# A change to a kernel

A Trainium2 kernel in raw Bass. Each change is traced through the code before it is run; then its result is given, and at the end why.

## The inputs

From the reference program:

~~~python
D_MODEL = 1024
BATCH = 1
SEQ = 512
DEPTH = 1
N_MIXERS = 2
N_ATTN_LAYERS = (DEPTH + N_MIXERS - 1) // N_MIXERS
N_FOURIER_LAYERS = DEPTH // N_MIXERS
N_DIFF_HEADS = 8
DIFF_HEAD_DIM = D_MODEL // N_DIFF_HEADS // 2
DIFF_V_DIM = 2 * DIFF_HEAD_DIM
Q_BLOCK = 128
N_FOURIER_GROUPS = 4
FOURIER_GROUP_DIM = D_MODEL // N_FOURIER_GROUPS
N_EXPERT_GROUPS = 4
EXPERTS_PER_GROUP = 4
N_EXPERTS = N_EXPERT_GROUPS * EXPERTS_PER_GROUP
EXPERT_TOP_K = 2
D_EXPERT = D_MODEL // 2
N_ADA = 6
ADA_INIT_SCALE = 0.5
EPS = 1e-6
DEPTH_2 = 2
N_ATTN_HEADS = 8
HEAD_DIM = D_MODEL // 16
ATTN_DIM = N_ATTN_HEADS * HEAD_DIM
FORGET_BIAS_MEAN = 3.0
POOL_WINDOWS = (2, 4, 8, 16)
N_POOL_GROUPS = len(POOL_WINDOWS)
POOL_GROUP_DIM = D_MODEL // 8
POOL_DIM = N_POOL_GROUPS * POOL_GROUP_DIM
EVEN_IN_DIM = 3 * ATTN_DIM + N_ATTN_HEADS + POOL_DIM
EVEN_MIX_DIM = ATTN_DIM + POOL_DIM
CONV_DIM = D_MODEL
CONV_WIDTH = 31
D_FF = 2816
FFN_CONV_WIDTH = 3
N_EVEN = (DEPTH_2 + 1) // 2
def setup_inputs(seed=0):
    out = dict(first_inputs(seed))
    for name, value in second_inputs(seed + 1).items():
        if name != "x":
            out[name + "_2"] = value
    return out
def setup_inputs(seed=0):
    import zlib
    import numpy as np
    out = dict(_drawn_inputs(seed))
    spreads = {}
    factors = {'norm_mix': 5.969,
     'norm_ffn': 4.306,
     'attn_lam_q1': 200.0,
     'attn_lam_k1': 53.16,
     'attn_lam_q2': 8.0,
     'attn_lam_k2': 8.0,
     'attn_subln': 6.316,
     'router_group_b': 8.0,
     'router_expert_b': 8.0,
     'even_q_norm_g_2': 6.118,
     'even_k_norm_g_2': 4.964,
     'odd_dw_b_2': 3.254,
     'odd_ln_b_2': 6.627,
     'ffn_conv_b_2': 3.172}
    for name, (base, spread) in spreads.items():
        noise = np.random.default_rng([zlib.crc32(name.encode()), seed]).standard_normal(out[name].shape)
        drawn = base * np.exp(spread * noise) if base else spread * noise
        out[name] = __import__('jax').numpy.asarray(drawn.astype(out[name].dtype))
    for name, factor in factors.items():
        out[name] = (out[name] * factor).astype(out[name].dtype)
    return out
~~~

## The kernel

This version passes the check below. Parts that the changes do not touch are left out, as marked.

~~~python
from contextlib import ExitStack
import concourse.bass as bass
from concourse import mybir
F32 = mybir.dt.float32
F32R = mybir.dt.float32r
I32 = mybir.dt.int32
U32 = mybir.dt.uint32
ALU = mybir.AluOpType
ACT = mybir.ActivationFunctionType
AX = mybir.AxisListType
P = 128
T = 512
NT = T // P
D = 1024
KC = D // P
H = 8
DH = 64
NE = 16
NG = 4
FE = 512
FEC = FE // P
FF = 2816
FC = FF // P
WIN = (2, 4, 8, 16)
TAPS = 31
SLOTS = 4
AHEAD = 2
RING = 12
PARTS_M = 6
AHEAD_M = 4
# ... lines 31 to 36 stand in the diff
A_GROUPS = 32 // SLOTS
STREAM_B = 180
POOL_TAPS = 9
SHIFTS = 4
GROUPS = P // 32
PE_SETS = 3
NEXT_SETS = 5
LAST_SETS = 6
DVE_TAPS = TAPS - POOL_TAPS - SHIFTS * PE_SETS
LAST_TAPS = TAPS - SHIFTS * LAST_SETS
SPLIT_AT = (4, 6)
LO_AT = (4, 7)
ON_FRESH = (3, 5, 7, 9)
CONV_I = 24
LAM_INIT = 0.2
Q2, K2, U2, OUT2 = 4, 5, 6, 16
# ... lines 53 to 58 left out
class Cols:
    def __init__(self, widths):
        self.at, self.n = {}, 0
        for name, w in widths:
            self.at[name] = (self.n, w)
            self.n += w
    def __getitem__(self, name):
        a, w = self.at[name]
# ... lines 67 to 75 left out
class Stream:
    def __init__(self, sem, name, src, raw, hi, lo, loaded=None, before=0):
        self.src, self.raw, self.hi, self.lo = src, raw, hi, lo
        self.loaded = [sem(f"{name}_loaded{s}") for s in range(SLOTS)] if loaded is None else loaded
        self.before = before
# ... lines 81 to 83 left out
    def load(self, sp, i, c, src_i=None):
        s = c % SLOTS
        j = i if src_i is None else src_i
        src = self.src[j:j + 1, s] if isinstance(j, int) else self.src[bass.ds(j, 1), s]
        sp.wait_ge(self.lo_done, i * SLOTS + (c + 1))
        sp.dma_start(self.raw[:, s, :], src).then_inc(self.loaded[s], 16)
# ... lines 90 to 106 left out
class ExpertStream:
    def __init__(self, sem, src, ring, hi, lo, loaded):
        self.src, self.ring, self.hi, self.lo = src, ring, hi, lo
# ... lines 110 to 113 left out
    def load(self, sp, base, i, c):
        sp.wait_ge(self.lo_done, base + (c + 1))
        src = self.src[i:i + 1, c] if isinstance(i, int) else self.src[bass.ds(i, 1), c]
        sp.dma_start(self.ring[:, c], src).then_inc(self.loaded[c][0], 16)
    def split_hi(self, act, base, lap, c):
        loaded, before = self.loaded[c % RING]
# ... lines 120 to 132 left out
def build(nc, a, out):
    ctx = ExitStack()
    with ctx:
# ... lines 136 to 149 left out
        tmp = sb("tmp", [P, 4, T])
# ... lines 151 to 156 left out
        at_p = tmp
# ... lines 158 to 191 left out
        with ExitStack() as st:
# ... lines 193 to 197 left out
            win_tmp = sb("win_tmp", [P, 16 + T], stack=st)
# ... lines 199 to 215 left out
        with ExitStack() as st:
# ... lines 217 to 222 left out
            prod = sb("prod", [P, 4, T], stack=st)
            sig = sb("sig", [P, 2, T], stack=st)
            part = sb("part", [P, 2, T], stack=st)
            shifted = sb("shifted", [P, 2, GROUPS, SHIFTS * (LAST_SETS - 1) + T], stack=st)
            glu = sb("glu", [P, 2, TAPS - 1 + T], stack=st)
            taps_w = sb("taps_w", [P, 32 + GROUPS * (PE_SETS * (KC - 2) + NEXT_SETS + LAST_SETS)], stack=st)
        with ExitStack() as st:
# ... lines 230 to 264 left out
            shift_read, shift_rows = e_x[1], e_y[1]
            std_of = tmp[:, 0].rearrange("p (t c) -> p t c", t=NT)
            router_c = e_y0[:, 10 * (NG + NE):11 * (NG + NE)]
            r_tok = e_y0[:, 12 * (NG + NE):12 * (NG + NE) + NT]
            gain_diag = [(e_silu, e_hid)[k // 4][:, k % 4 * P:(k % 4 + 1) * P] for k in range(KC)]
            wr_part = e_y0[:, 0:KC * (NG + NE)].rearrange("p (k n) -> p k n", k=KC)
            wr_sum = e_y0[:, KC * (NG + NE):(KC + 1) * (NG + NE)]
        h_dram = nc.dram_tensor("h_dram", (T, D), F32, kind="Internal").ap()
        s_dram = nc.dram_tensor("s_dram", (1, D), F32, kind="Internal").ap()
        y_dram = nc.dram_tensor("y_dram", (2 * T, D), F32, kind="Internal").ap()
        c_dram = nc.dram_tensor("c_dram", (H, T), F32, kind="Internal").ap()
        ps = ctx.enter_context(nc.psum_tensor("ps", [P, 8, T], F32))
        SSQ, RB = 7, 6
        def o_bank(h):
            return SSQ if h < 5 or h == H - 1 else h - 5
        def s_bank(g):
# ... lines 281 to 286 stand in the diff
            return g // 8, g % 2, g % 8 // 2
        def turned_at(t):
            return (0, 2, 4, 0)[t]
        R_AT = 2 * P
        LAM_AT = T - 2
        STEPS = NT * H
        CARRY = STEPS - 6
        V_MM = 2 * NT - 1
        EARLY = CONST["pick"].stop
        LATE_STEPS = 20
        def C(name, i=0, w=None):
            s = CONST[name]
            return const[:, s] if w is None else const[:, s.start + i:s.start + i + w]
        def PR(name, i=0, w=None):
            s = PARAM[name]
            return param[:, s] if w is None else param[:, s.start + i:s.start + i + w]
        def PR_at(name, i, per=1, off=0):
            s = PARAM[name]
            at = i * per + (s.start + off)
            return param[:, at:at + 1] if isinstance(i, int) else param[:, bass.ds(at, 1)]
# ... lines 307 to 321 left out
        x_new, sq_done, sq_free = sems("x_new sq_done sq_free")
# ... lines 323 to 342 left out
        v2_done, zeroed, u2_done = sems("v2_done zeroed u2_done")
        wf_hi_done, f_mm, f_copied = lam_e, v_mm, cond_done
        wf_done = sem("wf_done")
        f_step, f_exp = sems("f_step f_exp")
        negc_done, glu_zero = ones_done, rb_copied
        sel_done = sem("sel_done")
        c_stored, c_spread = in_c, y_loaded
        win_step, mix_step, mixed_done, pool_mm = sems("win_step mix_step mixed_done pool_mm")
        g_ck, g_nck, g_s, g_free, g_nm, g_exp, g_r, g_p = sems(
            "g_ck g_nck g_s g_free g_nm g_exp g_r g_p")
        g_tr, g_pt, g_o, g_hi, g_lo = sems("g_tr g_pt g_o g_hi g_lo")
        tap0, tap1, conv_done, silu2, gv_done, ghi_done, glo_done, down_done = sems(
            "tap0 tap1 conv_done silu2 gv_done ghi_done glo_done down_done")
        z_done, r_kept_done = sems("z_done r_kept_done")
        pe_taps = sem("pe_taps")
        taps_in, blocks_done = w2_in, sel_done
# ... lines 359 to 364 stand in the diff
            sp.dma_start(cond[:], a["c"]).then_inc(in_c, 16)
            sp.dma_start(x[:, 0:KC // 2], a["x"][0]).then_inc(in_x, 16)
            sp.dma_start(x[:, KC // 2:KC], a["x"][1]).then_inc(in_x1, 16)
            sp.dma_start(param[:], a["param"]).then_inc(in_param, 16)
            sp.dma_start(const[:, 0:EARLY], a["const"][:, 0:EARLY]).then_inc(in_param, 16)
            for f in range(KC):
                sp.dma_start(ada[:, f], a["ada_a"][f]).then_inc(in_ada[f], 16)
                if f < SLOTS:
                    sa.load(sp, 0, f)
                if f == SLOTS - 1:
                    sp.dma_start(const[:, EARLY:], a["const"][:, EARLY:]).then_inc(in_const, 16)
            def load_late(n):
                if n >= SLOTS:
                    sp.wait_ge(late_done, n - (SLOTS - 1))
                sp.dma_start(ada_late[:, n % SLOTS], a["ada_b4"][n]).then_inc(in_late[n % SLOTS], 16)
# ... lines 380 to 429 left out
                if h >= 4:
                    sp.wait_ge(g_free, 2 * NT * (h // 2 - 1))
                sp.dma_start(nck[:, h % 4], c_dram[h:h + 1].broadcast_to([P, T])).then_inc(c_spread[h % 4], 16)
            for c in range(SLOTS, 5 * SLOTS):
                sb_.load(sp, c // SLOTS, c % SLOTS)
                if c == Q2 + 4 + SLOTS:
                    sp.wait_ge(negc_done, 1 + 1)
                    sp.dma_start(c_dram, negc[0:H]).then_inc(c_stored, 16)
                    sp.wait_ge(c_stored, 16 + 16)
                    for h in range(1, 4):
                        spread_neg_c(h)
                if c in SPREAD_AFTER:
                    spread_neg_c(SPREAD_AFTER[c])
            with sp.Fori(5, CONV_I) as i:
                for c in range(SLOTS):
# ... lines 445 to 464 stand in the diff
                conv_loads(i, at, False)
            conv_loads(CONV_I + KC // 2 - 1, KC // 2 - 1, True)
            with sp.Fori(CONV_I + KC // 2, STREAM_B // SLOTS) as i:
                for c in range(SLOTS):
                    sb_.load(sp, i, c)
            for n, m in enumerate(LAST_FIRST):
                sp.wait_ge(x_new, 6 * KC + n + 1)
                sp.dma_start(out[:, m], x[:, m]).then_inc(out_sem, 16)
            sp.wait_ge(out_sem, 16 * KC)
        @block.scalar
        def _(act):
            norm = [0]
            def rms_square(n, j, k, ready=None, src=x, sem=x_new):
                if j == 0:
                    sqrt_table()
                if ready is not None:
                    act.wait_ge(sem, ready + j + 1)
                act.wait_ge(sq_free, KC * n + j + 1)
                act.activation(tmp[:, j % 4], src[:, k], ACT.Square).then_inc(sq_done, 1)
            def squares_of_both(ready):
                for j, k in enumerate(LAST_FIRST):
                    act.wait_ge(x_new, ready + j + 1)
                    act.wait_ge(sq_free, KC * 2 + max(4, 2 * j - 2))
                    act.activation(tmp[:, j % 4], x[:, k], ACT.Square).then_inc(sq_done, 1)
            def sqrt_table():
                act.activation(scrap[:, 0:1], ones[:, 0:1], ACT.Sqrt)
            def rms_squares(n, ready=None, src=x, order=range(KC), sem=x_new):
                for j, k in enumerate(order):
                    rms_square(n, j, k, ready, src, sem)
# ... lines 494 to 506 left out
            def rms_std(n):
                act.wait_ge(sq_free, 4 + KC * (n + 1))
                act.activation(std, ps[:, sum_bank(n), 0:P], ACT.Sqrt, bias=C("eps"), scale=1.0 / D).then_inc(std_done, 1)
            def hi_parts(at, bias=None, after={}):
                for k in range(KC):
                    act.wait_ge(t_done, at + k + 1)
                    if bias is None:
                        ins = act.activation(h_hi[:, k], tmp[:, k % 4], ACT.Copy)
                    else:
                        ins = act.activation(h_hi[:, k], tmp[:, k % 4], ACT.Identity, bias=bias(k))
# ... lines 517 to 525 left out
            for k in range(KC):
                if k == KC // 2:
                    act.wait_ge(in_x1, 16)
                act.wait_ge(sq_free, k + 1)
                act.activation(tmp[:, k % 4], x[:, k], ACT.Square).then_inc(sq_done, 1)
# ... lines 531 to 533 left out
            for k in range(KC):
                act.wait_ge(t_done, k + 1)
                act.activation(h_hi[:, k], tmp[:, k % 4], ACT.Identity, bias=mod[:, k:k + 1]).then_inc(hhi_done, 1)
# ... lines 537 to 555 left out
            def evict_qk(c, bank):
                h, key = (c - KC) // 2, c % 2
                sa.multiplied(act, 0, c)
                act.activation(hd_qk[:, h % 2, key], ps[:, bank], ACT.Copy, scale=1.0 if key else DH ** -0.5)\
# ... lines 560 to 592 left out
            evict_qk(KC + 2, SSQ)
# ... lines 594 to 596 left out
            for g in range(STEPS):
# ... lines 598 to 603 left out
                if g < CARRY and g % 2:
                    evict_qk(KC + 3 + g // 2, SSQ)
# ... lines 606 to 698 left out
            act.activation(rms_t[:, 1], ps[:, SSQ, 0:P], ACT.Sqrt, bias=C("eps"), scale=1.0 / D).then_inc(std_done, 1)
            act.sem_inc(sq_done, KC)
# ... lines 701 to 712 left out
            def square_qk(i, key):
                bank = 5 if key else 3 if i else SSQ
# ... lines 715 to 717 left out
                act.activation(sq2[:, key], ps[:, bank], ACT.Square).then_inc(b_sq, 1)
            def ln_qk(i, key):
                act.wait_ge(b_ms, 2 * i + key + 1)
                bank = SSQ if i else 2 + key
                act.activation(sq2[:, key], ps[:, bank], ACT.Ln, bias=C("eps")).then_inc(b_ln, 1)
# ... lines 723 to 728 left out
            def pooled_hi(g):
                act.wait_ge(pool_mm, g + 1)
                act.activation(a_hi[:, NG + g], ps[:, SSQ], ACT.Copy, scale=PR("pool_scale", g, 1)).then_inc(hhi_done, 1)
# ... lines 732 to 734 left out
            def g_exps(g):
                n = (head_step(g)[2] + 1) * P
                act.wait_ge(g_nm, g + 1)
                act.activation(tmp[:, g % 4, 0:n], tmp[:, g % 4, 0:n], ACT.Exp, bias=at_nm[:, g % 2, 0:1],
# ... lines 739 to 802 left out
            def ffn_act(f, n, t_at, i0, c0):
                rms_std(n)
                sb_.split_hi(act, i0, c0 + AHEAD)
                def up(it, first):
                    for c in range(SLOTS):
                        p, val = c // 2, c % 2
                        if c or not first:
# ... lines 810 to 812 left out
                        act.activation(tmp[:, c], ps[:, c], ACT.Identity,
                                       scale=PR_at("ffn_w", it, 6, 3 * p + (f * 2 + val) * 3 * FC + 2),
                                       bias=PR_at("ffn_b", it, 2, p + (f * 2 + val) * FC)).then_inc(tap0, 1)
                        if val:
                            act.wait_ge(conv_done, it * 4 + (f * 2 * FC + 4 + c))
                            act.activation(tmp[:, c - 1], tmp[:, c - 1], ACT.Silu).then_inc(silu2, 1)
                            act.wait_ge(gv_done, it * 2 + (f * FC + p + 1))
                            at = slice(p, p + 1) if first else bass.ds(it * 2 + p, 1)
                            act.activation(gv_hi[:, at], tmp[:, c:c + 1], ACT.Copy).then_inc(ghi_done, 1)
# ... lines 822 to 827 left out
                    for c in range(SLOTS):
                        sb_.split_hi(act, it + i1, c1 + c + AHEAD)
                for c in range(FC // SLOTS * SLOTS, last):
                    sb_.split_hi(act, i1, c1 + c + AHEAD)
            ffn_act(0, 4, 3 * KC, 6, 0)
            rms_squares(5, ready=4 * KC, order=LAST_FIRST)
            rms_std(5)
            sb_.split_hi(act, 22, 2 + AHEAD)
            hi_parts(4 * KC)
            def conv_act(it, first, last=False):
                for c in range(SLOTS):
                    if first and c == 1:
                        sb_.split_hi(act, 22, 2 + c + AHEAD)
                    if c % 2:
                        p = c // 2
                        sb_.multiplied(act, it + 22, 2 + c)
# ... lines 844 to 849 stand in the diff
                                       scale=PR_at("dw_w", it, 2 * TAPS, p * TAPS)).then_inc(prod_done, 1)
                        for j in range(1, POOL_TAPS):
                            if j in SPLIT_AT:
                                sb_.split_hi(act, it + 22, 2 + c + 3 + SPLIT_AT.index(j))
                            n = p * (POOL_TAPS - 1) + j - 1
                            act.wait_ge(part_step, it * (2 * POOL_TAPS - 2) + (n + 1))
                            act.activation(prod[:, n % 4], glu[:, p, j:j + T], ACT.Copy,
                                           scale=PR_at("dw_w", it, 2 * TAPS, p * TAPS + j)).then_inc(prod_done, 1)
            conv_act(0, True)
            with act.Fori(1, KC // 2 - 1) as it:
                conv_act(it, False)
            conv_act(KC // 2 - 1, False, True)
            rms_squares(7, ready=0, src=conv, sem=centred)
            rms_std(7)
            sb_.split_hi(act, 26, 2 + AHEAD)
            for k in range(KC):
                act.wait_ge(t_done, 5 * KC + k + 1)
                act.activation(act_out[:, k], tmp[:, k % 4], ACT.Silu, bias=PR("ln_b", k, 1)).then_inc(ln_silu, 1)
                act.wait_ge(ln_silu, k + 1)
                act.activation(c_hi[:, k], act_out[:, k], ACT.Copy).then_inc(hhi_done, 1)
            split_and_square(sb_, 26, 2, KC, 8, 5 * KC, 1, gain=1)
            ffn_act(1, 8, 6 * KC, 28, 2)
        @block.tensor
        def _(pe):
# ... lines 874 to 884 stand in the diff
                                     skip_group_check=True)
                last.then_inc(rb_done, 1)
            def unread(n):
                for _ in range(n):
                    pe.matmul(ps[:, 2], C("ident"), const[:, 0:T], start=True, stop=True, skip_group_check=True)
            def rms_sums(n, src=None, first=0):
                for k in range(first, KC):
                    if k == KC - 1 and n != MEAN:
                        unread(1)
                    rms_sum(n, k, src)
                if n != MEAN:
                    unread(2)
                pe.wait_ge(rstd_done, n + 1)
                spread(rstd, RB)
                unread(4)
            def parts_made(k, at):
                pe.wait_ge(hlo_done, at + k + 1)
            def product(dst, w, k, first, last, src_hi=None, src_lo=None):
# ... lines 903 to 905 left out
                pe.matmul(dst, hi, a_hi, start=first, stop=False, skip_group_check=True)
                pe.matmul(dst, hi, a_lo, start=False, stop=False, skip_group_check=True)
                return pe.matmul(dst, lo, a_hi, start=False, stop=last, skip_group_check=True)
            def two_products(i, c, banks, at=None, stream=sb_, between=None, src=None):
                stream.ready(pe, i, c + 1)
                for k in range(KC):
                    if between is not None:
                        between(k)
                    if at is not None and at(k) is not None:
                        parts_made(k, at(k))
                    for n in range(2):
                        last = product(ps[:, banks + n], stream.parts(c + n, k), k, k == 0, k == KC - 1,
                                       *(() if src is None else (src[0][:, k], src[1][:, k])))
                        if k == KC - 1:
                            last.then_inc(stream.used, 1)
            def product_t(dst, w, k, t, first, last):
                hi, lo = w
                tok = slice(t * P, (t + 1) * P)
                pe.matmul(dst, h_hi[:, k, tok], hi, start=first, stop=False, skip_group_check=True)
# ... lines 925 to 927 left out
            pe.sem_inc(sq_free, 4)
            pe.wait_ge(ones_done, 1)
            for k in range(KC):
                rms_sum(0, k)
# ... lines 932 to 943 left out
            def qk_part(c, bank, half):
# ... lines 945 to 948 left out
                for k in range(KC // 2 * half, KC // 2 * (half + 1)):
                    last = product(ps[:, bank], sa.parts(c, k), k, k == 0, k == KC - 1)
# ... lines 951 to 980 left out
            def turn_o(h):
                if h == 0:
                    pe.wait_ge(acc_free, 2 * H)
                elif h < 5 or h == H - 1:
# ... lines 985 to 1021 left out
            qk_part(KC + 2, SSQ, 0)
            scores(0)
            scores(1)
            qk_part(KC + 2, SSQ, 1)
            turn(0)
            for g in range(STEPS):
                if g <= CARRY:
                    scores(g + 2)
                elif g + 3 < STEPS:
                    scores(g + 3)
                if g < CARRY:
                    qk_part(KC + 3 + g // 2, SSQ, g % 2)
# ... lines 1034 to 1049 left out
            for m in range(2, KC):
# ... lines 1051 to 1053 left out
                for k in range(KC):
# ... lines 1055 to 1065 left out
                    if m >= 4 and k == 4:
                        rms_sum(1, m - 1)
                        of_raw(m - 1)
                last.then_inc(sa.used, 1)
                if m < 4:
                    rms_sum(1, m - 2)
                    if m == 3:
                        rms_sum(1, 2)
            pe.wait_ge(x_new, KC)
            logits(KC - 1)
            rms_sum(1, KC - 1)
# ... lines 1077 to 1081 left out
            pe.matmul(ps[:, SSQ, R_AT:R_AT + NT], std, C("pick").rearrange("p (t c) -> p t c", t=NT)[:, :, 0], start=True,
# ... lines 1083 to 1107 left out
            def slots_of(made):
                pe.wait_ge(onehot_done, made)
                for b in range(2 * NT):
                    last = pe.matmul(ps[:, SSQ, 0:NE * FIELDS], onehot[:, b // NT, b % NT],
# ... lines 1112 to 1133 left out
            def expert_in(base, c0, bank, second_half=None):
                for b in range(4):
# ... lines 1136 to 1138 left out
                    for j in range(2):
                        hi, lo = sm.parts(c0 + b, j, FE)
                        k = 2 * b + j
                        pe.matmul(ps[:, bank], e_hi[:, k], hi, start=(k == 0), stop=False, skip_group_check=True)
                        pe.matmul(ps[:, bank], e_lo[:, k], hi, start=False, stop=False, skip_group_check=True)
                        last = pe.matmul(ps[:, bank], e_hi[:, k], lo, start=False, stop=(k == KC - 1), skip_group_check=True)
# ... lines 1145 to 1208 left out
            for j, k in enumerate(LAST_FIRST):
                pe.wait_ge(sq_done, 2 * KC + j + 1)
                sum_of(tmp[:, j % 4], 0, j == 0, j == KC - 1)
                sum_of(tmp[:, j % 4], P, False, j == KC - 1, gain_sq[:, k])
            unread(2)
            pe.wait_ge(rstd_done, 3)
            spread(rstd, RB)
            unread(2)
# ... lines 1217 to 1229 left out
            def in_part(c, bank, k0, k1):
                for k in range(k0, k1):
                    last = product(ps[:, bank], sb_.parts(c, k), k, k == 0, k == KC - 1)
                if k1 == KC:
                    last.then_inc(sb_.used, 1)
            def q_part(i, k0, k1):
                if k0 == 0:
# ... lines 1237 to 1239 left out
                    elif i:
                        pe.wait_ge(qk_new, 2 * i - 1)
                in_part(Q2 + 3 * i, 3 if i else SSQ, k0, k1)
# ... lines 1243 to 1258 left out
            def mean_square(i, key):
# ... lines 1260 to 1262 left out
                elif i >= 2:
                    pe.wait_ge(hlo_done, 3 * KC + i - 1)
                elif i == 1:
                    pe.wait_ge(qk_new, 1)
                bank = SSQ if i else 2 + key
                pe.matmul(ps[:, bank], C("pair"), sq2[:, key], start=True, stop=True, skip_group_check=True).then_inc(b_ms, 1)
# ... lines 1269 to 1274 left out
            def running_sum():
                pe.wait_ge(f_step, 4)
                first = True
                for t in range(NT):
                    for j in range(t + 1):
                        last = pe.matmul(ps[:, RB, (NT + t) * H:(NT + t + 1) * H], C("upto") if j == t else ones[:],
                                         fl[:, 4, j * H:(j + 1) * H], start=first, stop=(j == t), skip_group_check=True)
                        first = False
# ... lines 1283 to 1292 left out
            def pooled(g):
# ... lines 1294 to 1298 left out
                pe.matmul(ps[:, SSQ], w_pool[:, g], win[:, g, 16:], start=True, stop=True, skip_group_check=True)\
# ... lines 1300 to 1315 left out
            def g_turn(g):
# ... lines 1317 to 1319 left out
                for k in range(head_step(g)[2] + 1):
                    last = pe.transpose(ps[:, 4, k * P:(k + 1) * P], tmp[:, g % 4, k * P:(k + 1) * P], C("ident"))
# ... lines 1322 to 1333 left out
            def out_part(m, k, last_k=False):
                if m not in began:
# ... lines 1336 to 1338 left out
                    elif m == 3:
                        pe.wait_ge(hlo_done, 3 * KC + NG)
                    elif m == 2:
# ... lines 1342 to 1368 left out
            for g in range(GSTEPS):
# ... lines 1370 to 1375 left out
                if more:
                    if t < 2:
                        k_part(i + 1, 4 * t, 4 * t + 4)
                    elif t < 6:
                        u_part(i + 1, 2 * t - 4, 2 * t - 2)
                    elif i + 2 < H // 2:
                        q_part(i + 2, 4 * t - 24, 4 * t - 20)
                    if t in (1, 2):
                        mean_square(i + 1, t - 1)
                    if t == 7:
                        pooled(i)
                for m, k in OUT_EARLY[g] if g in OUT_EARLY else ():
                    out_part(m, k)
                if g % 2:
                    g_values(g // 2)
                if g + 1 < GSTEPS:
                    g_turn(g + 1)
            for m in range(4):
                out_part(m, 3, True)
# ... lines 1395 to 1402 stand in the diff
                    sb_.ready(pe, i, c0 + m)
                    pe.wait_ge(x_new, x_at + m - 1)
# ... lines 1405 to 1416 stand in the diff
                def up(it, c):
                    sb_.ready(pe, it + i0, c0 + c)
                    pe.wait_ge(conv_done, it * 4 + (f * 2 * FC + c + 1))
                    for k in range(KC):
                        last = product(ps[:, c], sb_.parts(c0 + c, k), k, k == 0, k == KC - 1)
                    last.then_inc(sb_.used, 1)
                pe.wait_ge(conv_done, f * 2 * FC + 2)
                pe.wait_ge(x_new, (3 if f == 0 else 5) * KC + KC - 1)
                two_products(i0, c0, 0, lambda k: h_at, between=statistics)
                for c in range(2, SLOTS):
                    up(0, c)
                with pe.Fori(1, 2 * FC // SLOTS) as it:
                    for c in range(SLOTS):
                        up(it, c)
                i1 = i0 + 2 * FC // SLOTS
# ... lines 1432 to 1443 left out
                def down(i, c, k, first, last_k):
                    sb_.ready(pe, i, c)
                    for m in LAST_FIRST:
                        last = product(ps[:, m], sb_.parts(c, m), None, first, last_k, gv_hi[:, k], gv_lo[:, k])
# ... lines 1448 to 1452 left out
                with pe.Fori(1, FC // SLOTS) as it:
                    for c in range(SLOTS):
                        down(it + i1, c0 + c, bass.ds(it * SLOTS + c, 1), False, False)
# ... lines 1456 to 1461 left out
            def taps(it, p, last=False):
                q = it * 2 + p
                sets = (NEXT_SETS, LAST_SETS)[p] if last else PE_SETS
                at = GROUPS * (PE_SETS * min(q, KC - 2) + (NEXT_SETS if q == KC - 1 else 0))
                pe.wait_ge(shifted_in[p], it * (16 * GROUPS) + 16 * GROUPS)
                pe.wait_ge(sq_done, q + (MEAN * KC - 1))
                pe.wait_ge(blocks_done, 1 + (2 if last else 1))
                for n in range(sets):
                    for g in range(GROUPS):
                        done = pe.matmul(ps[32 * g:32 * (g + 1), 4 + p], blocks[:, at + (g * sets + n)],
                                         shifted[:, p, g, SHIFTS * n:SHIFTS * n + T], start=(n == 0), stop=(n == sets - 1),
                                         skip_group_check=True, tile_position=(0, 32 * g))
                done.then_inc(pe_taps, 1)
            def chunk_pair(it, first):
                if first:
                    two_products(22, 2, 0, lambda k: 4 * KC + NG)
                for c in range(2 if first else 0, SLOTS):
                    sb_.ready(pe, it + 22, 2 + c)
                    pe.wait_ge(glu_done, it * 2 + (c // 2 + 1))
                    for k in range(KC):
                        last = product(ps[:, c], sb_.parts(2 + c, k), k, k == 0, k == KC - 1)
                    last.then_inc(sb_.used, 1)
                    if c == 1:
                        taps(it - 1, 1)
                    if c == 3:
                        taps(it, 0, it == KC // 2 - 1)
            pe.sem_inc(pe_taps, 2)
            chunk_pair(0, True)
            for it in range(1, KC // 2):
# ... lines 1491 to 1496 stand in the diff
            project(26, 2, 5 * KC, 8, 5 * KC + NG)
            ffn_pe(1, 8, 6 * KC + NG, 28, 2)
        @block.vector
        def _(dve):
            def rms_spread(n, mean=False):
                if mean:
                    dve.wait_ge(sq_free, 4 + KC * (n + 1))
                    dve.tensor_scalar(rstd, ps[:, SSQ, 0:P], 1.0 / D, None, ALU.mult).then_inc(rstd_done, 1)
                else:
                    dve.wait_ge(std_done, n + 1 - (n > MEAN))
                    dve.reciprocal(rstd, std).then_inc(rstd_done, 1)
            def normalise(h_at, gain, bias=None, after={}):
                def chunk(k):
                    dve.scalar_tensor_tensor(out=tmp[:, k % 4], in0=x[:, k], scalar=gain(k), in1=ps[:, RB],
                                             op0=ALU.mult, op1=ALU.mult).then_inc(t_done, 1)
                def lo(k):
                    dve.wait_ge(hhi_done, h_at + k + 1)
                    if bias is None:
                        ins = dve.tensor_tensor(h_lo[:, k], tmp[:, k % 4], h_hi[:, k].bitcast(F32), ALU.subtract)
                    else:
                        ins = dve.scalar_tensor_tensor(out=h_lo[:, k], in0=tmp[:, k % 4], scalar=bias(k),
# ... lines 1518 to 1534 left out
            def column(src, col):
                return dve.tensor_tensor_reduce(out=src, in0=src, in1=cond[:], scale=1.0, scalar=PR("ada_b", col, 1),
# ... lines 1537 to 1542 left out
            for k in range(KC):
# ... lines 1544 to 1555 left out
                dve.scalar_tensor_tensor(out=tmp[:, k % 4], in0=x[:, k], scalar=scale1[:, k:k + 1], in1=rb_kept[:],
# ... lines 1557 to 1559 left out
                dve.scalar_tensor_tensor(out=h_lo[:, k], in0=tmp[:, k % 4], scalar=mod[:, k:k + 1],
# ... lines 1561 to 1691 left out
            def fields(at):
                return tok_table[:, :, :, at:at + 2].rearrange("p b e f -> p f b e")
# ... lines 1694 to 1701 left out
            dve.reciprocal(r_tok, ps[:, SSQ, R_AT:R_AT + NT]).then_inc(rstd_done, 1)
# ... lines 1703 to 1765 left out
            def hidden(base, c, n, e):
# ... lines 1767 to 1769 left out
                gate = slot_gate[:, e:e + 1] if isinstance(e, int) else slot_gate[:, bass.ds(e, 1)]
# ... lines 1771 to 1790 left out
            with dve.Fori(0, n_rounds) as r:
# ... lines 1792 to 1794 left out
                dve.tensor_copy(slot_table[:].rearrange("p e f -> p (e f)"), ps[:, SSQ, 0:NE * FIELDS]).then_inc(slot_idx, 1)
# ... lines 1796 to 1838 left out
            dve.wait_ge(sq_free, 4 + KC * 4)
            dve.tensor_scalar(rms_t[:, 3], ps[:, SSQ, 0:P], C("eps"), None, ALU.mult).then_inc(rms_step, 1)
            dve.wait_ge(rms_step, 1)
            dve.tensor_tensor(rms_t[:, 0], ps[:, SSQ, P:2 * P], rms_t[:, 3], ALU.add).then_inc(rms_step, 1)
# ... lines 1843 to 1880 left out
            def normed_qk(i, key):
                bank = 5 if key else 3 if i else SSQ
                gain = PR("k_norm") if key else gain_q[:, 0:1]
                dve.wait_ge(b_rt, 2 * i + key + 1)
                dve.scalar_tensor_tensor(out=qk2[:, i % 2, key], in0=ps[:, bank], scalar=gain, in1=sq2[:, key],
# ... lines 1886 to 1894 left out
            def pooled_lo(g):
                dve.wait_ge(hhi_done, 3 * KC + g + 1)
                dve.scalar_tensor_tensor(out=a_lo[:, NG + g], in0=ps[:, SSQ], scalar=PR("pool_scale", g, 1),
                                         in1=a_hi[:, NG + g].bitcast(F32), op0=ALU.mult, op1=ALU.subtract)\
                   .then_inc(hlo_done, 1)
            def g_biased(g):
# ... lines 1901 to 1904 left out
                elif q == 0:
# ... lines 1906 to 1910 left out
                dve.tensor_tensor_reduce(out=tmp[:, g % 4, 0:n], in0=ps[:, 2 * j, 0:n], in1=nck[:, h % 4, 0:n], scale=1.0,
# ... lines 1912 to 1917 left out
            def g_normed(g):
# ... lines 1919 to 1922 left out
                dve.tensor_scalar(tmp[:, g % 4, 0:n], tmp[:, g % 4, 0:n], at_r[:, g % 2, 0:1], None, ALU.mult)\
# ... lines 1924 to 1933 left out
            for g in range(GSTEPS):
# ... lines 1935 to 1951 left out
                for at, pool in ((2, 0), (10, 1), (18, 2), (24, 3)):
                    if g == at:
# ... lines 1954 to 1975 left out
            def ffn_dve(f, n, h_at, i0, c0):
# ... lines 1977 to 1982 left out
                def lo_part(it, p):
                    dve.wait_ge(ghi_done, it * 2 + (f * FC + p + 1))
                    at = slice(p, p + 1) if isinstance(it, int) else bass.ds(it * 2 + p, 1)
                    dve.tensor_tensor(gv_lo[:, at], tmp[:, 2 * p + 1:2 * p + 2], gv_hi[:, at].bitcast(F32), ALU.subtract)\
                       .then_inc(glo_done, 1)
                def up(it, first):
                    for c in range(SLOTS):
# ... lines 1990 to 1992 left out
                        if c or not first:
                            sb_.split_lo(dve, it + i0, c0 + c + AHEAD)
                        dve.wait_ge(tap0, it * 4 + (f * 2 * FC + c + 1))
                        for tap in (1, 0):
# ... lines 1997 to 1999 left out
                            dve.scalar_tensor_tensor(
                                out=tmp[:, c, back:], in0=ps[:, c, 0:T - back],
                                scalar=PR_at("ffn_w", it, 6, 3 * p + (f * 2 + val) * 3 * FC + tap),
                                in1=tmp[:, c, back:], op0=ALU.mult, op1=ALU.add).then_inc(tap1 if tap else conv_done, 1)
                        if val:
                            dve.wait_ge(silu2, it * 2 + (f * FC + p + 1))
                            dve.wait_ge(conv_done, it * 4 + (f * 2 * FC + 4 + c + 1))
                            dve.tensor_tensor(tmp[:, c], tmp[:, c - 1], tmp[:, c], ALU.mult).then_inc(gv_done, 1)
# ... lines 2008 to 2026 left out
            dve.memset(glu[:, :, 0:TAPS - 1], 0.0).then_inc(glu_zero, 1)
            dve.wait_ge(glu_zero, 1 + 1)
            dve.sem_inc(glu_done, 2)
# ... lines 2030 to 2033 left out
            def at(ap, q):
                return ap[:, q:q + 1] if isinstance(q, int) else ap[:, bass.ds(q, 1)]
            def taps_dve(it, p):
# ... lines 2037 to 2040 left out
                for n in range(DVE_TAPS):
# ... lines 2042 to 2045 left out
                    elif on:
                        dve.wait_ge(part_done, q + 3)
                    acc = fresh if on else own
                    src = part[:, p:p + 1] if on and on not in before else acc
                    if n in LO_AT:
                        sb_.split_lo(dve, it + 22, 2 + p * 2 + 6 + LO_AT.index(n))
                    dve.scalar_tensor_tensor(out=at(conv, q) if n == ON_FRESH[-1] else acc, in0=glu[:, p:p + 1, j:j + T], scalar=PR_at("dw_w", it, 2 * TAPS, p * TAPS + j),
                                             in1=src, op0=ALU.mult, op1=ALU.add).then_inc(dve_tap, 1)
                    before[on] = n
                dve.wait_ge(dve_tap, (q + 1) * DVE_TAPS)
                dve.tensor_tensor(at(conv, q), at(conv, q), own, ALU.add).then_inc(sq_done, 1)
            def next_taps():
                q, p = KC - 2, 0
                dve.wait_ge(part_done, q + 3)
                dve.scalar_tensor_tensor(out=conv[:, q], in0=glu[:, p, TAPS - 2:TAPS - 2 + T], scalar=PR("dw_w", q * TAPS + TAPS - 2, 1),
                                         in1=part[:, p], op0=ALU.mult, op1=ALU.add).then_inc(dve_tap, 1)
                dve.wait_ge(pe_taps, q + 3)
                dve.scalar_tensor_tensor(out=ps[:, 4], in0=glu[:, p, TAPS - 1:TAPS - 1 + T], scalar=PR("dw_w", q * TAPS + TAPS - 1, 1),
                                         in1=ps[:, 4], op0=ALU.mult, op1=ALU.add).then_inc(dve_tap, 1)
                dve.wait_ge(dve_tap, q * DVE_TAPS + 2)
                dve.tensor_tensor(conv[:, q], conv[:, q], ps[:, 4], ALU.add).then_inc(sq_done, 1)
            def last_taps():
                q, p, before = KC - 1, 1, (KC - 2) * DVE_TAPS + 2
                fresh = ps[:, RB], ps[:, 4]
                dve.wait_ge(sq_done, MEAN * KC + KC - 1)
                for n in range(LAST_TAPS):
                    j = TAPS - LAST_TAPS + n
                    src, w, acc = glu[:, p, j:j + T], PR("dw_w", q * TAPS + j, 1), fresh[n % 2]
                    if n >= 2:
                        dve.wait_ge(dve_tap, before + n - 1)
                        ins = dve.scalar_tensor_tensor(out=conv[:, q] if n == LAST_TAPS - 1 else acc, in0=src, scalar=w, in1=acc,
                                                       op0=ALU.mult, op1=ALU.add)
                    elif n:
                        ins = dve.tensor_scalar(acc, src, w, None, ALU.mult)
                    else:
                        ins = dve.tensor_scalar(acc, src, w, PR("dw_b", q, 1), ALU.mult, ALU.add)
# ... lines 2082 to 2086 left out
                dve.tensor_tensor(conv[:, q], conv[:, q], ps[:, 5], ALU.add).then_inc(sq_done, 1)
            def conv_pair(it, first, last=False):
                for c in range(SLOTS):
                    if first and c == 1:
                        sb_.split_lo(dve, 22, 2 + c + AHEAD)
                    if c % 2:
# ... lines 2093 to 2096 left out
                        dve.tensor_tensor(glu[:, p, TAPS - 1:], ps[:, c - 1], sig[:, p], ALU.mult).then_inc(glu_done, 1)
                        if first and p == 0:
# ... lines 2099 to 2102 left out
                        elif p:
                            taps_dve(it, 0)
                        elif not first:
# ... lines 2106 to 2115 left out
            rms_spread(7)
            sb_.split_lo(dve, 26, 2 + AHEAD)
            dve.wait_ge(rb_done, 8)
            for k in range(KC + 2):
                if k < KC:
                    if k >= 4:
                        dve.wait_ge(ln_silu, k - 3)
                    dve.scalar_tensor_tensor(out=tmp[:, k % 4], in0=conv[:, k], scalar=PR("ln_g", k, 1), in1=ps[:, RB],
                                             op0=ALU.mult, op1=ALU.mult).then_inc(t_done, 1)
                if k >= 2:
                    dve.wait_ge(hhi_done, 5 * KC + NG + k - 1)
                    dve.tensor_tensor(c_lo[:, k - 2], act_out[:, k - 2], c_hi[:, k - 2].bitcast(F32), ALU.subtract)\
                       .then_inc(hlo_done, 1)
            add_projected(26, 2, 1)
            ffn_dve(1, 8, 6 * KC + NG, 28, 2)
        @block.gpsimd
# ... lines 2132 to 2137 stand in the diff
            pool.memset(e_x[0][:], 0.0).then_inc(zeroed, 1)
            pool.wait_ge(shift_done, 1)
            pool.memset(e_x[1][:], 0.0).then_inc(zeroed, 1)
            pool.wait_ge(rounds_done, 1)
            n_rounds = pool.value_load(rounds[0:1, 0:1], min_val=1, max_val=NT)
            pool.wait_ge(zeroed, 2)
            def column(ap, e):
                return ap[:, e:e + 1] if isinstance(e, int) else ap[:, bass.ds(e, 1)]
            def gather(r, e, s, copied):
                pool.wait_ge(e_turned, r * NE + e + 1)
                settle(0)
                pool.tensor_copy(src_e[:, s:s + 1], column(slot_src, e)).then_inc(idx_ready, 1)
                pool.wait_ge(idx_ready, copied)
                settle(1)
                if isinstance(e, int) and e == 1:
                    pool.wait_ge(h_stored, 16 * NT)
                pool.indirect_dma_start(e_x[s][:], None, h_dram, bass.IndirectOffsetOnAxis(ap=src_e[:, s:s + 1], axis=0),
                                        bounds_check=T - 1, oob_is_err=False).then_inc(fetched[s], 16)
            def scatter(r, e, s, copied):
# ... lines 2157 to 2160 left out
                pool.indirect_dma_start(y_dram, bass.IndirectOffsetOnAxis(ap=dst_e[:, s:s + 1], axis=0), e_y[s][:], None,
# ... lines 2162 to 2185 left out
            pool.wait_ge(y_turned, KC)
            settle(0)
            pool.memset(u2[:, :, 0:16], 0.0).then_inc(zeroed, 1)
            pool.wait_ge(zeroed, 3)
            def window(g, d):
                n, w = g * (g + 1) // 2 + d, 2 ** d
                src = u2[:, g] if d == 0 else win[:, g] if (g - d) % 2 else win_tmp[:]
                dst = win_tmp[:] if (g - d) % 2 else win[:, g]
                if d == 0:
                    pool.wait_ge(zeroed, 3)
                    pool.wait_ge(u2_done, g + 1)
                else:
                    pool.wait_ge(win_step, n)
                pool.tensor_tensor(dst[:, 2 * w - 1:], src[:, 2 * w - 1:], src[:, w - 1:16 + T - w], ALU.add)\
                   .then_inc(win_step, 1)
# ... lines 2201 to 2206 stand in the diff
            pool.sem_inc(part_step, 4)
            pool.wait_ge(taps_in, 32 + 16)
            settle(2)
            n = GROUPS * PE_SETS * (KC - 2)
            for at, many in ((0, n), (n, GROUPS * (NEXT_SETS + LAST_SETS))):
                shape = [P, many, 32]
                pool.tensor_tensor(blocks[:, at:at + many], taps_w[:, 0:32].unsqueeze(1).broadcast_to(shape),
                                   taps_w[:, 32 + at:32 + at + many].unsqueeze(2).broadcast_to(shape), ALU.mult).then_inc(blocks_done, 1)
            def summed(it, p):
                for j in range(1, POOL_TAPS):
                    n = p * (POOL_TAPS - 1) + j - 1
                    pool.wait_ge(prod_done, it * (2 * POOL_TAPS) + (p * POOL_TAPS + j + 1))
                    pool.wait_ge(part_step, it * (2 * POOL_TAPS - 2) + (n + 4))
                    pool.tensor_tensor(part[:, p], prod[:, n % 4], part[:, p], ALU.add).then_inc(part_step, 1)
                pool.wait_ge(part_step, it * (2 * POOL_TAPS - 2) + (p * (POOL_TAPS - 1) + (POOL_TAPS - 1) + 4))
                settle(p).then_inc(part_done, 1)
            with pool.Fori(0, KC // 2 - 1) as it:
# ... lines 2224 to 2229 stand in the diff
    w = w.reshape(TAPS, KC, GROUPS, 32)
    def of(q, first, sets):
        return w[first:first + SHIFTS * sets, q].reshape(sets, SHIFTS, GROUPS, 32).transpose(3, 1, 2, 0).reshape(P, -1)
    return np.concatenate([(p // SHIFTS == c).astype(np.float32)] + [of(q, POOL_TAPS, PE_SETS) for q in range(KC - 2)]
                          + [of(KC - 2, POOL_TAPS, NEXT_SETS), of(KC - 1, 0, LAST_SETS)], 1)
def columns(v):
    import numpy as np
    return np.ascontiguousarray(np.reshape(v, (-1, P)).T)
def constants():
    import numpy as np
    p = np.arange(P)[:, None]
    c = np.arange(P)[None, :]
    f = np.zeros((P, CONST.n), np.float32)
    f[:, CONST["ident"]] = p == c
    f[:, CONST["before"]] = p < c
# ... lines 2245 to 2336 left out
~~~

## The check

Each version is built for the chip and then run in the instruction-level simulator with its race detector on. The run must end, and the outputs must be finite and agree with the reference within bounds. A version can fail by a data race, a semaphore race, a deadlock, NaN or inf, wrong values, a read of memory that it has not written, or a refusal by the build. The simulator fills memory that was never written with NaN and refuses most reads of bytes that still belong to an earlier tile.

## Change 1, to the kernel above

~~~diff
--- before.py
+++ after.py
@@ -31,6 +31,7 @@
 FIELDS = 5
 PHASE = 56
 MEAN = 6
+SUMMED = KC - 2
 EPS = 1e-6
 BIG = 1e30
 LAST_FIRST = [KC - 1, KC - 2] + list(range(KC - 2))
@@ -281,6 +282,8 @@
             return 0 if g >= CARRY else g % 2 * 2
         def p_bank(m):
             return 2 + m if m < 2 else 4 + m % 2
+        def squares_of(n):
+            return {4: win_tmp[:, 0:T], 8: prod[:, 0]}[n]
         def sum_bank(n):
             return 2 if n == 4 else SSQ
         def head_step(g):
@@ -359,6 +362,10 @@
         shifted_in = [sem(f"shifted_in{p}") for p in range(2)]
         sig_done, glu_done, dve_tap, prod_done, part_step, part_done, centred, ln_silu = sems(
             "sig_done glu_done dve_tap prod_done part_step part_done centred ln_silu")
+        def shifted_rows(p, g, first, sets):
+            n = SHIFTS * (sets - 1) + T
+            rows = glu[32 * g:32 * (g + 1), p, first:first + n]
+            return shifted[:, p, g, 0:n], bass.AP(rows.tensor, rows.offset, [rows.ap[0], [1, SHIFTS], rows.ap[1]])
         block = ctx.enter_context(nc.Block())
         @block.sync
         def _(sp):
@@ -445,20 +452,17 @@
                     sb_.load(sp, i, c)
             sp.wait_ge(x_new, 5 * KC)
             sp.dma_start(taps_w[:], a["taps_w"]).then_inc(taps_in, 16)
-            def shift_rows_of(q, p, first, sets):
-                n = SHIFTS * (sets - 1) + T
+            def shift_rows_of(q, p, first, sets, groups=GROUPS):
                 sp.wait_ge(glu_done, q + 3)
-                for g in range(GROUPS):
-                    rows = glu[32 * g:32 * (g + 1), p, first:first + n]
-                    src = bass.AP(rows.tensor, rows.offset, [rows.ap[0], [1, SHIFTS], rows.ap[1]])
-                    sp.dma_start(shifted[:, p, g, 0:n], src).then_inc(shifted_in[p], 16)
+                for g in range(groups):
+                    sp.dma_start(*shifted_rows(p, g, first, sets)).then_inc(shifted_in[p], 16)
             def conv_loads(i, at, last):
                 for c in range(SLOTS):
                     sb_.load(sp, i, c)
                     if c % 2:
                         p = c // 2
                         sets = (NEXT_SETS, LAST_SETS)[p] if last else PE_SETS
-                        shift_rows_of(at * 2 + p, p, 0 if last and p else POOL_TAPS, sets)
+                        shift_rows_of(at * 2 + p, p, 0 if last and p else POOL_TAPS, sets, GROUPS // 2 if last and p else GROUPS)
             with sp.Fori(0, KC // 2 - 1) as at:
                 i = at + CONV_I
                 sp.lower_val(i)
@@ -844,6 +848,9 @@
                         act.wait_ge(glu_done, it * 2 + (p + 1))
                         act.activation(sig[:, p], ps[:, c], ACT.Sigmoid).then_inc(sig_done, 1)
                         if last and p:
+                            act.wait_ge(glu_done, KC + 2)
+                            for g in range(GROUPS // 2, GROUPS):
+                                act.dma_start(*shifted_rows(p, g, 0, LAST_SETS)).then_inc(shifted_in[p], 16)
                             continue
                         act.wait_ge(glu_done, it * 2 + (2 + p + 1))
                         act.activation(part[:, p], glu[:, p, 0:T], ACT.Identity, bias=PR_at("dw_b", it, 2, p),
@@ -874,11 +881,19 @@
             def rms_sum(n, k, src=None):
                 pe.wait_ge(sq_done, KC * n + k + 1)
                 sum_of(tmp[:, k % 4] if src is None else src[:, k], 0, k == 0, k == KC - 1, bank=sum_bank(n))
-            def sum_of(sq, at, first, end, by=None, bank=SSQ):
+            def sum_of(sq, at, first, end, by=None, bank=SSQ, free=True):
                 for t in range(NT):
                     last = pe.matmul(ps[32 * t:32 * (t + 1), bank, at:at + P], ones[:, 0:32] if by is None else by, sq[:, t * P:(t + 1) * P],
                                      start=first, stop=end, skip_group_check=True, tile_position=(0, 32 * t))
-                last.then_inc(sq_free, 1)
+                if free:
+                    last.then_inc(sq_free, 1)
+            def rms_three(n, j):
+                if j == SUMMED - 1:
+                    pe.wait_ge(sq_free, 4 + KC * n + SUMMED)
+                    sum_of(squares_of(n), 0, True, False, bank=sum_bank(n), free=False)
+                elif j >= SUMMED:
+                    pe.wait_ge(sq_done, KC * n + j + 1)
+                    sum_of(tmp[:, j % 4], 0, False, j == KC - 1, bank=sum_bank(n))
             def spread(rows, bank):
                 for t in range(NT):
                     last = pe.matmul(ps[:, bank, t * P:(t + 1) * P], C("pick", t * P, P), rows, start=True, stop=True,
@@ -1395,8 +1410,8 @@
             for m in range(4, KC):
                 for k in range(KC):
                     out_part(m, k, k == KC - 1)
-                for j in ((0, 1), (2,), (3, 4), (5,))[m - 4]:
-                    rms_sum(4, j)
+                if m == KC - 1:
+                    rms_three(4, SUMMED - 1)
             def project(i, c0, x_at, norm, h_at=0):
                 two_products(i, c0, 4, lambda k: h_at, src=(c_hi, c_lo))
                 for m in range(2, KC):
@@ -1405,12 +1420,12 @@
                     for k in range(KC):
                         last = product(ps[:, 4 + m % 2], sb_.parts(c0 + m, k), k, k == 0, k == KC - 1, c_hi[:, k], c_lo[:, k])
                     last.then_inc(sb_.used, 1)
-                    rms_sum(norm, m - 2)
+                    rms_three(norm, m - 2)
             def ffn_pe(f, n, h_at, i0, c0):
                 def statistics(k):
                     if k == 3:
-                        rms_sum(n, KC - 2)
-                        rms_sum(n, KC - 1)
+                        rms_three(n, KC - 2)
+                        rms_three(n, KC - 1)
                     if k == KC - 1:
                         pe.wait_ge(rstd_done, n + 1)
                         spread(rstd, RB)
@@ -1491,6 +1506,8 @@
                 chunk_pair(it, False)
             for k in range(KC - 2):
                 rms_sum(MEAN, k, conv)
+            pe.wait_ge(glu_done, KC + 2)
+            unread(2)
             taps(KC // 2 - 1, 1, True)
             rms_sums(MEAN, src=conv, first=KC - 2)
             rms_sums(7)
@@ -2132,6 +2149,13 @@
         def _(pool):
             def settle(slot):
                 return pool.tensor_tensor(pool_carrier[:, slot:slot + 1], C("one"), C("one"), ALU.mult)
+            def add_squares(n):
+                total = squares_of(n)
+                for j in range(1, SUMMED):
+                    pool.wait_ge(sq_done, KC * n + j + 1)
+                    if j > 1:
+                        pool.wait_ge(sq_free, 4 + KC * n + j)
+                    pool.tensor_tensor(total, tmp[:, 0] if j == 1 else total, tmp[:, j % 4], ALU.add).then_inc(sq_free, 2 if j == 1 else 1)
             pool.sem_inc(idx_ready, 1)
             pool.sem_inc(y_free, 2)
             pool.wait_ge(x_new, 1)
@@ -2201,6 +2225,7 @@
             for g in range(NG):
                 for d in range(g + 1):
                     window(g, d)
+            add_squares(4)
             pool.wait_ge(x_new, 5 * KC)
             settle(0)
             pool.sem_inc(part_done, 2)
@@ -2224,6 +2249,7 @@
                 for p in range(2):
                     summed(it, p)
             summed(KC // 2 - 1, 0)
+            add_squares(8)
 def tap_blocks(w):
     import numpy as np
     p, c = np.arange(P)[:, None], np.arange(32)[None, :]
~~~

### Trace

1. The hunks, in order.
   - `SUMMED = KC - 2` = 6.
   - `squares_of`: norm 4 maps to `win_tmp[:, 0:T]`, norm 8 to `prod[:, 0]`.
   - `shifted_rows` holds the source and destination of one shift DMA.
   - SP: `shift_rows_of` takes `groups`, which is 2 for the last chunk with p = 1.
   - ACT: in that case it issues the DMAs of groups 2 and 3, incrementing `shifted_in[1]`.
   - PE: `sum_of` gains `free`, and `rms_three` is new.
   - PE: the norm 4 and norm 8 sums move to `rms_three` (after the out parts, in `project`, in `statistics`).
   - PE: `glu_done` wait and `unread(2)` (bank 2) before the last `taps`.
   - Pool: `add_squares` is defined, then called for 4 after the windows and for 8 after the last `summed`.

2. Shapes of `shifted_rows`. For the ACT call, first = 0 and sets = 6, so n = 4*5 + 512 = 532. `shifted` has last dimension `SHIFTS * (LAST_SETS - 1) + T` = 532, and `glu` has 30 + 512 = 542 columns. The furthest source element is 3 + 531 = 534, inside the row. The access pattern is the removed one verbatim, with source partitions in dim 0. ACT is an HWDGE queue, and the Trainium skill (DMA page) permits plain copies there.

3. Does the split of the DMAs leave the `shifted_in[1]` total right? For it = 0, 1, 2 SP gives 4*16 each, in all 192. For the last, SP gives 32 and ACT gives 32, in all 256. PE waits `it * 64 + 64` = 256 at it = 3. That is the full total, so neither queue's part can satisfy it.

4. Could ACT's increments meet the earlier wait of 192, or its DMAs overwrite `shifted` early? ACT waits `glu_done >= KC + 2` = 10. DVE starts with `sem_inc(glu_done, 2)` and adds one per chunk, so 10 is the eighth, q = 7. SP's wait was and is `q + 3` = 10. Both queues thus start from the same event, and every ordering that event carries over the old rows serves ACT equally. The lines by which DVE protects `glu` are left out (2093-2096). The printed wait values match.

5. Can the ACT wait hang? The line before is the Sigmoid with `sig_done`, which DVE's multiply into `glu` needs, and it is issued before the wait. The other operand is `ps[:, 2]`, from a PE chunk earlier than bank 3. DVE's multiply needs nothing that ACT issues after the wait: the next items on ACT are `rms_squares(7, ... centred)` and split 26. No cycle appears.

6. `unread(2)` writes bank 2 with start set. The last live content of bank 2 is the c = 2 half, read by the multiply `ps[:, c - 1]` with c = 3. PE now waits `glu_done >= 10`, which fires on that multiply's completion. The Trainium skill (PSUM page) makes a same bank and quadrant access by two engines an error, and this wait separates them. Other PSUM users about then are `next_taps` on bank 4, `last_taps` on banks 6 and 4, its final add and the last `taps` on bank 5, and sums in 7. The bank 2 question is closed.

7. `add_squares(4)` by hand. j = 1 waits `sq_done >= 34`, covering the squares in `tmp[:, 0]` and `tmp[:, 1]`, writes `win_tmp[:, 0:T]`, and adds 2 to `sq_free`, 36 to 38. j = 2 waits `sq_done` 35 and `sq_free` 38, reads `tmp[:, 2]`, gives 39. j = 5 waits 38 and 41, reads `tmp[:, 1]` with the sixth square, gives 42. The wait on its own previous increment makes the accumulation ordered on Pool, as the Trainium skill requires where instructions are not a barrier between cores.

8. ACT's reuse of `tmp`. It waits `sq_free >= KC*n + j + 1`: j = 4 needs 37, met by 38 after slot 0 is read; j = 5 needs 38, slot 1 read in the same instruction; j = 6 needs 39, after j = 2 read slot 2; j = 7 needs 40, after j = 3 read slot 3. No early overwrite arises. Pool's j = 4 needs the fifth square, which needs 37, already given; no deadlock.

9. PE part. `rms_three(4, 5)` after m = 7 waits `sq_free >= 42`, then sums the total with start, no stop, no increment. `statistics` at k = 3 takes j = 6 (`tmp[:, 2]`, `sq_done` 39) and j = 7 (`tmp[:, 3]`, stop), giving 43 and 44. `rms_std(4)` waits 4 + 40 = 44. Each PE increment follows Pool's six, so no wait can be met by a different mixture. Could Pool's increment of 2 come before norm 3's total of 36? DVE waits 36 for norm 3 before anything that leads to norm 4's squares, so no.

10. Bank 2 for norm 4: the sum begins later than before, and Pool's `sq_done` waits carry ACT's `x_new` waits with them. The sums removed between m = 4 and 6 also removed PE waits on `sq_done`; the waits inside `out_part` guarding its banks are partly left out (1336-1342). The printed ones show it has its own.

11. Who owns `win_tmp` then? The last window, g = 3, d = 3, reads `win_tmp` into `win[:, 3]`. The next writer is Pool's j = 1, after `sq_done` 34, which follows x_new, which follows the out products, which include the pooled matmul of the windows. Tiles of later stacks are filled in ffn 0 (`gv_hi`, `gv_lo`) and from `x_new` 5*KC (`taps_w`), after norm 4 has ended. The DVE memset of `glu` stands after `ffn_dve(0)`, whose waits follow the norm.

12. Norm 8. Base is 4 + 64 = 68; j = 1 waits `sq_done` 66 and gives 70, j = 5 gives 74, PE waits 4 + 64 + 6 = 74, then 75 and 76, and `rms_std(8)` waits 76. `prod[:, 0]` was last read by `summed(3, 0)` at n = 4, whose result is waited for on `part_step`. ACT writes no `prod` after it, since the last p = 1 takes `continue`. Bank 7's earlier reader, `rms_std(7)`, precedes norm 8's squares. In `project`, m - 2 runs 0 to 5, so only m = 7 acts; banks 4 and 5 are separate.

13. Operand legality: Pool adds fp32 SBUF tiles of [128, 512], no PSUM. `then_inc(sq_free, 2)` is an increment above 1 on a compute instruction; the Trainium skill's overview speaks of compute semaphores incrementing by 1, while the kernel's `sem_inc` uses larger steps. No printed line shows a refusal.

14. Weighing: every count agrees, and no fault followed from the printed lines. The riskiest new access is `unread(2)` on bank 2, closed by `pe.wait_ge(glu_done, KC + 2)`; next is the Pool accumulation, closed by its `sq_free` wait. The remaining doubt is in the left-out `out_part` waits and the increment of 2. The forecast is a pass.

Verdict before the run: it passes the check (chance of passing: 79 in 100).

### Result

The version passed the check. It also gave the right result on a Trainium2 chip.

## Why change 1 passed

A near version failed with a data race:

~~~text
PsumBankConflict: PSUM bank conflict (core 0): PE WRITE(ps) and the earlier DVE READ(ps) both use PSUM bank 2, partitions 0-31, and nothing orders them: the earlier instruction is DVE instruction #1497 and engine PE is only synchronized with DVE instructions through #1496.
Prior Instruction I-10909 : DVE TensorTensor wait:S[part_done]>=8 out=[dt.float32@glu_set+572:[[1084, 128], [1, 512]]] in=[dt.float32@ps_set+1024:[[4096, 128], [1, 512]], dt.float32@sig_set+512:[[1024, 128], [1, 512]]] op=AluOpType.mult  update:S[glu_done]++1
[cut]
~~~

From that version to this one:

~~~diff
--- before.py
+++ after.py
@@ -1507,4 +1507,5 @@
             for k in range(KC - 2):
                 rms_sum(MEAN, k, conv)
+            pe.wait_ge(glu_done, KC + 2)
             unread(2)
             taps(KC // 2 - 1, 1, True)
~~~

The easiest place to break is the new `unread(2)`, two throwaway matmuls that write `ps[:, 2]` just before the last `taps`. Bank 2 still holds the c = 2 half of the final chunk pair, which DVE reads in `dve.tensor_tensor(glu[:, p, TAPS - 1:], ps[:, c - 1], sig[:, p], ALU.mult)`. Before the change, the first PE step there that followed that multiply was the `shifted_in[1]` wait inside `taps`. The new matmuls stand ahead of it and need an order of their own.

`pe.wait_ge(glu_done, KC + 2)` gives it: DVE adds 2 at the start and 1 for each of eight multiplies, so 10 means the q = 7 multiply has finished.

The near version lacks only that line. Its message names a PE write to bank 2 against a DVE multiply. That multiply reads `ps_set+1024` (2 * 512, bank 2), writes `glu_set+572` (542 + 30, so p = 1) and updates `glu_done`. PE was synchronized only through #1496, one short of #1497. The message does not name the PE instruction, but the printed order leaves only the matmuls of `unread(2)`: the sums before them write bank 7, and `taps` after them begins with the `shifted_in[1]` wait for 256, which SP and ACT complete only after `glu_done` has reached 10.

The deciding rule is in the message and in the Trainium skill's PSUM page: two engines on one bank and quadrant must be ordered.

The trace in hindsight. The forecast was right. Step 6 decided it: it tied `unread(2)` to the multiply on `ps[:, c - 1]` and closed the pair with the wait for 10, which the near version's message bears out. Recounted: `shifted_in[1]` reaches 192 + 32 + 32 = 256; `sq_free` goes 36, 38, 39, 40, 41, 42, then 44 for norm 4, and 68, 70 to 74, then 76 for norm 8. The result refuted no step, but the reason that step 7 gives is loose: the rule on Pool cores asks for a wait where a different core wrote the partitions, and here every operand spans the same 128 partitions, so each core rereads its own.

Steps 4, 10 and 14 leaned on left-out lines, for DVE's guard of `glu` and for the waits in `out_part`. The result settles both for this program, and the doubt in step 13: `then_inc(sq_free, 2)` on Pool builds and gave the right result on the chip.

To carry over. When filler matmuls are inserted ahead of an existing wait, find the last reader on another engine of the PSUM bank they write, and check that a wait on that reader's completion comes before the first of them.
